# A change to a kernel

A Trainium2 kernel in Tile. Each change is traced through the code before it is run; then its result is given, and at the end why.

## The inputs

From the reference program:

~~~python
D_MODEL = 1024
BATCH = 1
SEQ = 256
DEPTH = 2
GRID_W = 64
CTX_LEN = 256
HEAD_DIM = 64
N_BRANCH = 4
BRANCH_W = 256
MLA_HEADS = 4
MLA_NOPE = 64
MLA_ROPE = 32
MLA_V = 64
MLA_Q_RANK = 256
MLA_KV_RANK = 256
ML_HEADS = 4
ML_HEAD_DIM = 64
ML_CHUNK = 128
WG_HEADS = 4
WG_KV_HEADS = 2
WINDOW = 128
Q_BLOCK = 128
FN_GROUPS = 4
FN_GROUP_W = 64
D_FF = 2816
ROPE_BASE = 10000.0
EPS = 1e-6
IN_SPLITS = (MLA_Q_RANK, MLA_KV_RANK, MLA_ROPE,
             ML_HEADS * ML_HEAD_DIM, ML_HEADS * ML_HEAD_DIM, ML_HEADS * ML_HEAD_DIM, ML_HEADS * ML_HEAD_DIM, 4 * ML_HEADS,
             WG_HEADS * HEAD_DIM, WG_KV_HEADS * HEAD_DIM, WG_KV_HEADS * HEAD_DIM,
             FN_GROUPS * FN_GROUP_W)
D_IN = sum(IN_SPLITS)
kernel_name = "hybrid_dit_mla_mlstm_swa_fnet"
_drawn_inputs = setup_inputs
def setup_inputs(seed: int = 0) -> dict:
    key = jax.random.key(seed)
    ks = jax.random.split(key, 32)
    f32 = jnp.float32
    L, D = DEPTH, D_MODEL
    def nrm(k, shape, scale=1.0):
        return jax.random.normal(k, shape, f32) * scale
    def gain(k, shape):
        return 1.0 + nrm(k, shape, 0.05)
    f_bias = jnp.linspace(3.0, 6.0, ML_HEADS, dtype=f32)
    b_ml_gates = jnp.concatenate([
        nrm(ks[14], (L, ML_HEADS), 0.1),
        f_bias + nrm(ks[15], (L, ML_HEADS), 0.1),
        nrm(ks[16], (L, ML_HEADS), 0.1),
        f_bias + nrm(ks[17], (L, ML_HEADS), 0.1)], axis=-1)
    return {
        "x": nrm(ks[0], (BATCH, SEQ, D)),
        "c": nrm(ks[1], (BATCH, D)),
        "ctx": nrm(ks[2], (BATCH, CTX_LEN, D)),
        "c_ctx": nrm(ks[3], (D,)),
        "w_mod": nrm(ks[4], (L, D, 6 * D), 0.5 * D ** -0.5),
        "b_mod": nrm(ks[5], (L, 6 * D), 0.02),
        "g_pre_mix": gain(ks[6], (L, D)),
        "g_post_mix": gain(ks[7], (L, D)),
        "g_pre_ffn": gain(ks[8], (L, D)),
        "g_post_ffn": gain(ks[9], (L, D)),
        "w_in": nrm(ks[10], (L, D, D_IN), D ** -0.5),
        "g_qa": gain(ks[11], (L, MLA_Q_RANK)),
        "w_uq": nrm(ks[12], (L, MLA_Q_RANK, MLA_HEADS * (MLA_NOPE + MLA_ROPE)), MLA_Q_RANK ** -0.5),
        "g_kva": gain(ks[13], (L, MLA_KV_RANK)),
        "w_ukv": nrm(ks[18], (L, MLA_KV_RANK, MLA_HEADS * (MLA_NOPE + MLA_V)), MLA_KV_RANK ** -0.5),
        "w_ml_conv": nrm(ks[19], (L, 3, 2 * ML_HEADS * ML_HEAD_DIM), 3 ** -0.5),
        "b_ml_gates": b_ml_gates,
        "wg_sink": nrm(ks[20], (L, WG_HEADS), 0.5),
        "w_gate": nrm(ks[21], (L, N_BRANCH, D, D), D ** -0.5),
        "b_gate": nrm(ks[22], (L, N_BRANCH, D), 0.02),
        "w_branch": nrm(ks[23], (L, N_BRANCH, BRANCH_W, D), BRANCH_W ** -0.5),
        "w_out": nrm(ks[24], (L, D, D), D ** -0.5),
        "w_up": nrm(ks[25], (L, D, 2 * D_FF), D ** -0.5),
        "w_ffn_conv": nrm(ks[26], (L, 3, D_FF), 3 ** -0.5),
        "b_ffn_conv": nrm(ks[27], (L, D_FF), 0.02),
        "w_down": nrm(ks[28], (L, D_FF, D), D_FF ** -0.5),
    }
def setup_inputs(seed=0):
    import zlib
    import numpy as np
    out = dict(_drawn_inputs(seed))
    spreads = {}
    factors = {'g_post_ffn': 2.732,
     'g_qa': 8.0,
     'g_kva': 8.0,
     'wg_sink': 8.0,
     'b_gate': 8.0,
     'b_ffn_conv': 7.67}
    for name, (base, spread) in spreads.items():
        noise = np.random.default_rng([zlib.crc32(name.encode()), seed]).standard_normal(out[name].shape)
        drawn = base * np.exp(spread * noise) if base else spread * noise
        out[name] = jnp.asarray(drawn.astype(out[name].dtype))
    for name, factor in factors.items():
        out[name] = (out[name] * factor).astype(out[name].dtype)
    return out
~~~

## The kernel

This version passes the check below. Parts that the changes do not touch are left out, as marked.

~~~python
from contextlib import ExitStack, nullcontext
import numpy as np
import concourse.bass as bass
import concourse.tile as tile
from concourse import mybir
from concourse._compat import with_exitstack
F32 = mybir.dt.float32
F32R = mybir.dt.float32r
BF16 = mybir.dt.bfloat16
I32 = mybir.dt.int32
AF = mybir.ActivationFunctionType
ALU = mybir.AluOpType
AX = mybir.AxisListType
D = 1024
KT = D // 128
SEQ = 256
CTX = 256
T = CTX + SEQ
NT = T // 128
L = 2
D_FF = 2816
NF = D_FF // 128
GRID_W = 64
EPS = 1e-6
BIG = 1e30
MLA_SCALE = 96.0 ** -0.5
WG_SCALE = 0.125
V_BMOD, V_GPRE, V_GPOST, V_GPREF, V_GPOSTF = 0, 48, 56, 64, 72
V_GQA, V_GKVA, V_MLCONV, V_BGATE = 80, 82, 84, 96
V_FCONV, V_FB, V_MLB, V_SINK, V_N = 128, 194, 216, 232, 236
C_ID, C_ONE, C_DFT, C_CC, C_CS = 0, 128, 256, 768, 896
C_WCOS, C_WSIN, C_MCOS, C_MSIN = 1024, 1280, 1536, 1792
C_TU, C_TL, C_K = 2048, 2176, 2304
C_MASK, C_N = 2304, 2816
WMAX = 1024
FG = (8, 7, 7)
NA, NB = 432, 256
KA, KB = 2, 4
AHEAD = 2
# ... lines 40 to 55 left out
    def tables(nf):
        inv = (np.float32(10000.0) ** (-np.arange(nf, dtype=np.float32) / np.float32(nf))).astype(np.float32)
        cos, sin = [], []
        for pos in (row, col):
            a = (inv[:, None] * pos[None, :]).astype(np.float32)
            cos += [np.cos(a.astype(np.float64))] * 2
            sin += [-np.sin(a.astype(np.float64)), np.sin(a.astype(np.float64))]
        return np.concatenate(cos), np.concatenate(sin)
# ... lines 64 to 77 left out
def fm(a):
    return np.swapaxes(a.reshape(a.shape[:-1] + (-1, 128)), -1, -2)
def tiles_fm(w):
    l, k, m = w.shape
    return w.reshape(l, k // 128, 128, m // 128, 128).transpose(0, 3, 2, 1, 4).reshape(l, m // 128, 128, -1)
def pack(x, c, ctx, c_ctx, w_mod, b_mod, g_pre_mix, g_post_mix, g_pre_ffn, g_post_ffn,
         w_in, g_qa, w_uq, g_kva, w_ukv, w_ml_conv, b_ml_gates, wg_sink,
         w_gate, b_gate, w_branch, w_out, w_up, w_ffn_conv, b_ffn_conv, w_down):
    A = {}
# ... lines 87 to 109 left out
        A[n] = t.reshape(L, KT, 128, -1).transpose(0, 2, 1, 3).reshape(L, 128, -1)
# ... lines 111 to 123 left out
    up = tiles_fm(w_up).reshape(L, 2, NF, 128, 1024)
# ... lines 125 to 127 left out
class Net:
    def __init__(self, ctx, tc, A, dbg=None):
        self.tc, self.nc, self.A, self.dbg = tc, tc.nc, A, dbg
        pool = lambda n, **k: ctx.enter_context(tc.tile_pool(name=n, **k))
        self.cp = pool("cp", bufs=1)
        self.wp = pool("wp", bufs=3)
        self.up = pool("up", bufs=16)
        self.hp = pool("hp", bufs=16)
        self.tp = pool("tp", bufs=6)
        self.sp = pool("sp", bufs=3)
        self.dp = pool("dp", bufs=2, space=bass.MemoryType.DRAM)
        self.ps = pool("ps", bufs=4, space=bass.MemoryType.PSUM)
        self.n = 0
    def nm(self, s):
        self.n += 1
        return f"{s}_{self.n}"
    def u(self, shape, dt=F32):
        return self.up.tile([128] + list(shape), dt, tag="u", name=self.nm("u"))
    def t2(self, shape, dt=F32, tag="t2", bufs=None):
        tag = {"kwg": "kr", "P": "pp", "PT": "pp", "ytm": "pp", "dg": "pp", "yt": "pp", "cv": "pp"}.get(tag, tag)
        bufs = {"t2": 8, "rs": 2, "kr": 2, "pp": 5, "tg": 2}[tag]
        return self.tp.tile([128] + list(shape), dt, tag=tag, name=self.nm(tag), bufs=bufs)
    def sm(self, shape, tag, dt=F32, bufs=3):
        return self.sp.tile([128] + list(shape), dt, tag=tag, name=self.nm(tag), bufs=bufs)
    def pg(self, shape):
        return self.ps.tile([128] + list(shape), F32, tag="g", name=self.nm("pg"), bufs=3)
    def pa(self, shape):
        return self.ps.tile([128] + list(shape), F32, tag="a", name=self.nm("pa"), bufs=5)
    def pf(self, shape):
        self.turn = not getattr(self, "turn", False)
        return self.pa(shape) if self.turn else self.pg(shape)
    def weights(self, src, cols, ahead=False):
        nc = self.nc
        st = self.wp.tile([128, WMAX], F32, tag="st", name=self.nm("st"))
        if ahead:
            hi, lo = self.u([WMAX], F32R), self.u([WMAX], F32R)
        else:
            hi = self.wp.tile([128, WMAX], F32R, tag="wh", name=self.nm("wh"))
            lo = self.wp.tile([128, WMAX], F32R, tag="wl", name=self.nm("wl"))
        nc.sync.dma_start(out=st[:, :cols], in_=src)
        held = self.held > 0
        self.held -= 1
        with self.tc.issue_after(self.act) if held else nullcontext():
            nc.scalar.copy(hi[:, :cols], st[:, :cols])
        with self.tc.issue_after(self.res) if held else nullcontext():
            (nc.gpsimd if ahead or held else nc.vector).tensor_tensor(lo[:, :cols], st[:, :cols], hi.bitcast(F32)[:, :cols], op=ALU.subtract)
        return hi, lo
    def mm3_steps(self, out, pairs, n=None):
        mm = self.nc.tensor.matmul
        n = n or len(pairs)
        for i, (ah, al, bh, bl) in enumerate(pairs):
            mm(out, ah, bh, start=i == 0, stop=False)
            mm(out, ah, bl, start=False, stop=False)
            mm(out, al, bh, start=False, stop=i == n - 1)
            yield 3 * bh.shape[-1]
    def mm3(self, out, pairs):
        for _ in self.mm3_steps(out, pairs):
            pass
    def gemm_steps(self, out, w, x, cols, k0=0, m=128, ms=128, off=0):
        wh, wl = w
        pairs = []
        for k, (xh, xl) in enumerate(x):
            s = slice(off + (k0 + k) * ms, off + (k0 + k) * ms + m)
            pairs.append((wh[:, s], wl[:, s], xh[:, cols], xl[:, cols]))
        return self.mm3_steps(out, pairs)
    def gemm(self, *args, **kw):
        for _ in self.gemm_steps(*args, **kw):
            pass
    def fill(self, us):
        self.owed = min(self.owed, 0) + us * 2400
        while self.owed > 0 and self.fillers:
            try:
                self.owed -= next(self.fillers[0])
            except StopIteration:
                self.fillers.pop(0)
    def finish(self, f):
        while f in self.fillers:
            self.fill(1)
        self.owed = 0
    def gemm_tm(self, outs, x, ws, n, kg):
        steps = []
        for tt, out in outs:
            cols = slice(tt * 128, tt * 128 + 128)
            pairs = []
            for k, (xh, xl) in enumerate(x):
                s = slice((k % kg) * n, (k % kg) * n + n)
                pairs.append((k // kg, s, xh[:, cols], xl[:, cols]))
            steps.append(self.mm3_steps(out, ((xh, xl, ws[i][0][:, s], ws[i][1][:, s]) for i, s, xh, xl in pairs), len(pairs)))
        return zip(*steps, strict=True)
    def split(self, hi, lo, src, scale=None):
        nc = self.nc
        if scale is None:
            nc.scalar.copy(hi, src)
            nc.vector.tensor_tensor(lo, src, hi.bitcast(F32), op=ALU.subtract)
        else:
            nc.scalar.activation(hi, src, AF.Copy, scale=scale)
            nc.vector.scalar_tensor_tensor(lo, src, scale, hi.bitcast(F32), op0=ALU.mult, op1=ALU.subtract)
    def stack_q(self, dst, src, cols):
        nc = self.nc
        for i in range(2):
            own, oth = slice(64 * i, 64 * i + 64), slice(64 - 64 * i, 128 - 64 * i)
            nc.scalar.copy(dst[own, i, cols], src[own, cols])
            nc.vector.tensor_tensor(dst[oth, i, cols], src[own, cols], dst.bitcast(F32)[own, i, cols], op=ALU.subtract)
    def stack_k(self, hi, lo, src, cols):
        nc = self.nc
        for i in range(2):
            own, oth = slice(64 * i, 64 * i + 64), slice(64 - 64 * i, 128 - 64 * i)
            nc.scalar.copy(hi[own, i, cols], src[own, cols])
            nc.scalar.copy(hi[oth, i, cols], src[own, cols])
            nc.vector.tensor_tensor(lo[own, cols], src[own, cols], hi.bitcast(F32)[own, i, cols], op=ALU.subtract)
# ... lines 238 to 254 left out
    def spread(self, r):
        n = r.shape[-1]
        ps = self.pa([T])
        for j in range(n):
            self.nc.tensor.transpose(ps[:, j * 128:j * 128 + 128], r[:, j:j + 1].to_broadcast([128, 128]), self.ident)
        return ps[:, :n * 128]
    def sums(self, out, parts, n):
        prev = None
        for j in range(n):
            for i, p in enumerate(parts):
                ins = self.nc.tensor.matmul(out[:, j:j + 1], p[:, j * 128:j * 128 + 128], self.one[:, 0:1], start=i == 0, stop=i == len(parts) - 1)
                if i == 0:
                    self.chain(ins, prev)
            prev = (ins.ins if hasattr(ins, "ins") else ins).name
    def squares(self, tiles, cols):
        nc = self.nc
        w = cols.stop - cols.start
        part = []
        for i in range(0, len(tiles), 2):
            a, b = self.t2([w]), self.t2([w])
            nc.scalar.activation(a, tiles[i][:, cols], AF.Square)
            nc.scalar.activation(b, tiles[i + 1][:, cols], AF.Square)
            nc.vector.tensor_tensor(a, a, b, op=ALU.add)
            part.append(a)
        return part
    def rstd(self, tiles, cols, room):
        n = (cols.stop - cols.start) // 128
        part = self.squares(tiles, cols)
        room()
        ps = self.pa([NT])
        self.sums(ps, part, n)
        v = self.sm([16], "nv", bufs=1)[:, :n]
        self.nc.vector.tensor_scalar(v, ps[:, :n], 1.0 / (128 * len(tiles)), EPS, op0=ALU.mult, op1=ALU.add)
        return self.spread(self.rsqrt(v))
    def new_pair(self):
        return tuple(self.hp.tile([128, T], F32R, tag="h", name=self.nm(n)) for n in ("hh", "hl"))
    def new_h(self):
        return [self.new_pair() for _ in range(KT)]
    def modulate(self, h, m, c0, r, Am, Bm, vector=False):
        nc = self.nc
        oc = slice(c0, T)
        hi, lo = h[m]
        t = self.t2([T])
        nc.vector.tensor_tensor(t[:, oc], self.x[m][:, oc], r, op=ALU.mult)
        for cs, b in self.streams(c0):
            a, s = Am[:, m, b:b + 1], Bm[:, m, b:b + 1]
            nc.scalar.activation(hi[:, cs], t[:, cs], AF.Identity, scale=a, bias=s)
            if vector:
                nc.vector.tensor_scalar(t[:, cs], t[:, cs], a, s, op0=ALU.mult, op1=ALU.add)
            else:
                nc.scalar.activation(t[:, cs], t[:, cs], AF.Identity, scale=a, bias=s)
        nc.vector.tensor_tensor(lo[:, oc], t[:, oc], hi.bitcast(F32)[:, oc], op=ALU.subtract)
    def post_tile(self, src, m, c0, G, more):
        nc = self.nc
        oc = slice(c0, T)
        yg = self.acc[:, m, oc]
        new = [self.t2([T])[:, oc] for _ in range(3 if more else 1)]
        nc.scalar.activation(new[0], src[:, oc], AF.Square)
        for cs, b in self.streams(c0):
            act = nc.scalar.activation(self.acc[:, m, cs], src[:, cs], AF.Identity, scale=G[:, m, b:b + 1])
        if more:
            act = nc.scalar.activation(new[2], yg, AF.Square)
            nc.vector.tensor_tensor(new[1], self.x[m][:, oc], yg, op=ALU.mult)
        if m == 0:
            self.run3 = new
        elif m < KT - 1:
            for a, b in zip(self.run3, new):
                nc.vector.tensor_tensor(a, a, b, op=ALU.add)
        else:
            self.last3 = new
            self.act = getattr(act, "ins", act)
            self.held = 3
    def post_sums(self, parts, first):
        for i, p in parts:
            o = self.s12[32 * i - 32:32 * i] if i else self.s0
            self.nc.tensor.matmul(o[:, :p.shape[-1]], self.one[:, :o.shape[0]], p, start=first, stop=not first)
    def post_runs(self):
        self.s0, self.s12 = self.pa([T]), self.pa([T])
        self.post_sums(enumerate(self.run3), True)
    def fold(self, ps, w):
        p = ps.shape[0]
        tr = self.t2([w])[:p]
        self.nc.vector.transpose(tr, ps[:, :w])
        return tr.rearrange("p (j r) -> p j r", r=32)[:, :, 0]
    def unfold(self, r):
        J = r.shape[-1]
        o = self.t2([T], tag="rs")[:, :32 * J]
        self.nc.vector.transpose(o.rearrange("p (j r) -> p j r", r=32), r.unsqueeze(2).to_broadcast([128, J, 32]))
        return o
    def post_end(self, c0, more):
        nc = self.nc
        w = T - c0
        J = w // 32
        small = lambda t: self.sm([16], t, bufs=1)[:, :J]
        v, p, q, r4 = small("nv"), small("np"), small("nq"), small("nr")
        v2 = self.xms[0:32, c0 // 32:]
        parts = list(enumerate(self.last3))
        self.fill(0.4)
        self.post_sums(parts[:1], False)
        self.post_sums(parts[1:], False)
        self.fill(4)
        with self.tc.manual_schedule(engines={mybir.EngineType.DVE}):
            nc.vector.tensor_scalar(v, self.fold(self.s0, w), 1.0 / D, EPS, op0=ALU.mult, op1=ALU.add)
            if not more:
                return self.unfold(self.rsqrt(v)), None
            s, rb = [], []
            r = self.rsqrt(v, lambda: s.append(self.fold(self.s12[0:64], w)))
            s = s[0]
            nc.vector.tensor_tensor(p[32:64], s[32:64], r[32:64], op=ALU.mult)
            nc.vector.scalar_tensor_tensor(q[0:32], s[0:32], 2.0, p[32:64], op0=ALU.mult, op1=ALU.add)
            nc.vector.tensor_tensor(q[0:32], q[0:32], r[0:32], op=ALU.mult)
            nc.vector.scalar_tensor_tensor(v2, q[0:32], 1.0 / D, v2, op0=ALU.mult, op1=ALU.add)
            r2 = self.rsqrt(v2, lambda: rb.append(self.unfold(r)))
            for i in range(4):
                nc.vector.tensor_copy(r4[32 * i:32 * i + 32], r2)
            rx = self.unfold(r4)
        return rb[0], rx
    def residual(self, m, c0, rb, eng=None):
        eng = eng or self.nc.vector
        oc = slice(c0, T)
        t = self.t2([T])
        eng.tensor_tensor(t[:, oc], self.acc[:, m, oc], rb, op=ALU.mult)
        ins = eng.tensor_tensor(self.x[m][:, oc], self.x[m][:, oc], t[:, oc], op=ALU.add)
        if m == 0:
            self.res = getattr(ins, "ins", ins)
    def streams(self, c0):
        return [(slice(s, s + 256), 1 if s == 0 else 0) for s in (0, 256) if s >= c0]
    def new_pair(self):
        return tuple(self.hp.tile([128, T], F32R, tag="h", name=self.nm(n)) for n in ("hh", "hl"))
    def new_h(self):
        return [self.new_pair() for _ in range(KT)]
    def load_x(self, c0, queue=None):
        nc = self.nc
        self.x = []
        for m in range(0, KT, 2):
            t = self.u([2, T])
            (queue or nc.gpsimd).dma_start(out=t[:, :, c0:], in_=self.xd[:, m:m + 2, c0:])
            self.x += [t[:, 0], t[:, 1]]
    def start(self):
        nc, A = self.nc, self.A
        self.k = self.cp.tile([128, C_K], F32, tag="k", name="k")
        self.vec = [self.cp.tile([128, V_N], F32, tag=f"vec{l}", name=f"vec{l}") for l in range(L)]
        cin = self.cp.tile([128, 16], F32, tag="cin", name="cin")
        self.xms = self.cp.tile([128, T // 32], F32, tag="xms", name="xms")
        self.cs = self.cp.tile([128, KT, 32], F32, tag="cs", name="cs")
        nc.sync.dma_start(out=cin, in_=A["c"])
        nc.sync.dma_start(out=self.vec[0], in_=A["vecs"][0])
        nc.sync.dma_start(out=self.k[:, :256], in_=A["consts"][:, :256])
        self.xd = A["x"]
        self.load_x(0, nc.sync)
        nc.vector.memset(self.cs, 0.0)
        nc.scalar.activation(self.cs[:, :, 0:2], cin.rearrange("p (k t) -> p k t", t=2), AF.Silu)
        self.one = self.k[:, C_ONE:C_ONE + 128]
        self.ident = self.k[:, C_ID:C_ID + 128]
    def start2(self):
        nc, A = self.nc, self.A
        nc.sync.dma_start(out=self.k[:, 256:], in_=A["consts"][:, 256:C_K])
        wm = self.t2([T])
        nc.sync.dma_start(out=wm, in_=A["consts"][:, C_MASK:C_MASK + 512])
        for l in range(1, L):
            nc.sync.dma_start(out=self.vec[l], in_=A["vecs"][l])
        self.sel = self.cp.tile([128, 8], F32R, tag="sel", name="sel")
        nc.gpsimd.memset(self.sel.bitcast(F32), 0.0)
        for i in range(3):
            nc.vector.tensor_copy(self.sel[32 * i:32 * i + 8], self.ident[0:8, 0:8])
        self.idb = self.cp.tile([128, 128], BF16, tag="idb", name="idb")
        self.masks = self.cp.tile([128, 4, 128], BF16, tag="masks", name="masks")
        nc.vector.tensor_copy(self.idb, self.ident)
        nc.vector.tensor_copy(self.masks, wm.rearrange("p (a b) -> p a b", a=4))
    def kc(self, o, n, p=slice(0, 128)):
        return self.k[p, o:o + n]
    def mod_rounds(self, l, rounds, first, rest, pre):
        nc = self.nc
        if rounds[0] == 0:
            self.mods[l] = self.cp.tile([128, 48, 2], F32, tag=f"mod{l}", name=f"mod{l}")
        mods = self.mods[l]
        steps = [(r, k) for r in rounds for k in range(KT)]
        loaded = []
        def load(r, k, queue):
            st = self.u([4, 256])
            queue.dma_start(out=st, in_=self.A["wmod"][l, r, k].rearrange("p (g n) -> p g n", g=4))
            loaded.append(st)
        for rk in steps[:pre]:
            load(*rk, first)
        yield 0
        b = self.vec[l][:, V_BMOD:V_BMOD + 48].unsqueeze(2).to_broadcast([128, 48, 2])
        for i, (r, k) in enumerate(steps):
            if i + pre < len(steps):
                load(*steps[i + pre], rest)
            if k == 0:
                ps = self.pa([256])
            st = loaded.pop(0)
            for g in range(4):
                nc.tensor.matmul(ps[32 * g:32 * g + 32], self.cs[:, k], st[:, g], start=k == 0, stop=k == KT - 1)
            if k == KT - 1:
                tr = self.t2([256], tag="kr")
                nc.vector.transpose(tr, ps)
                src = tr.rearrange("p (t c) -> p t c", c=32)[:, :, 0:2]
                if r < 2:
                    src = src.rearrange("p (s m) t -> p s m t", s=2)
                    for s in range(2):
                        o = slice(8 * s + 4 * r, 8 * s + 4 * r + 4)
                        nc.vector.tensor_tensor(mods[:, o], src[:, s], b[:, o], op=ALU.add)
                else:
                    o = slice(8 * r, 8 * r + 8)
                    nc.vector.tensor_tensor(mods[:, o], src, b[:, o], op=ALU.add)
            yield 1200
    def gain(self, l, seg, vcol, plus_one, name, ms=(0, KT), o=None):
        nc = self.nc
        if o is None:
            o = self.cp.tile([128, KT, 2], F32, tag=f"{name}{l}", name=f"{name}{l}")
        n = ms[1] - ms[0]
        g = self.vec[l][:, vcol + ms[0]:vcol + ms[1]].unsqueeze(2).to_broadcast([128, n, 2])
        src = self.mods[l][:, seg * 8 + ms[0]:seg * 8 + ms[1]]
        dst = o[:, ms[0]:ms[1]]
        if plus_one:
            nc.vector.scalar_tensor_tensor(dst, src, 1.0, g, op0=ALU.add, op1=ALU.mult)
        else:
            nc.vector.tensor_tensor(dst, src, g, op=ALU.mult)
        return o
    def shift(self, l, seg):
        return self.mods[l][:, seg * 8:seg * 8 + 8]
    def rope(self, dst, src, cos, sin, perm):
        nc = self.nc
        n = dst.shape[0]
        b = dst.base_partition() if hasattr(dst, "base_partition") else None
        w = dst.shape[-1]
        full = self.t2([w])
        t = full[self.rows]
        nc.vector.stream_shuffle(t, src, perm)
        nc.vector.tensor_tensor(t, t, sin, op=ALU.mult)
        nc.vector.tensor_tensor(dst, src, cos, op=ALU.mult)
        nc.vector.tensor_tensor(dst, dst, t, op=ALU.add)
    def win(self, l, t, h, cols):
        w = self.weights(self.A["win"][l, t], 1024)
        ps = self.pg([T])
        self.gemm(ps[:, cols], w, h, cols)
        return ps
    def win_steps(self, l, t, h, cols):
        w = self.weights(self.A["win"][l, t], 1024)
        ps = self.pg([T])
        yield from self.gemm_steps(ps[:, cols], w, h, cols)
        return ps
    def tm_weights(self, l, i, ahead=False):
        name, n, kg, i = ("wta", NA, KA, i) if i < 4 else ("wtb", NB, KB, i - 4)
        return self.weights(self.A[name][l][:, kg * i * n:kg * (i + 1) * n], kg * n, ahead)
    def tm_start(self, h):
        self.tm = [self.pf([T]) for _ in range(NT)]
        self.tm_steps = self.gemm_tm([(tt, ps[:, :NA]) for tt, ps in enumerate(self.tm)], h, self.wtm, NA, KA)
    def token_major(self, l, h, c0):
        nc = self.nc
        self.vml = self.u([NT, 4, 65])
        self.vwg = self.cp.tile([128, NT, 2, 65], F32, tag="vwg", name=self.nm("vwg"))
        self.gt = self.cp.tile([128, NT, 16], F32, tag="gt", name=self.nm("gt"))
# ... lines 509 to 513 left out
        for _ in self.tm_steps:
            pass
        for tt, ps in enumerate(self.tm):
# ... lines 517 to 526 left out
    def newy(self):
        return self.u([2, T], F32R), self.u([2, T], F32R)
# ... lines 529 to 533 left out
        for si, (cs, _) in enumerate(self.streams(c0)):
# ... lines 535 to 556 left out
    def chain(self, ins, prev):
        if prev is not None:
            self.tc.add_manual_dep(ins.ins if hasattr(ins, "ins") else ins, prev, mybir.DependencyInfo(
                mybir.DependencyClass.NoSync, mybir.DependencyReason.DATA), reason="one accumulation at a time in a bank")
    def pv(self, O, j, lhs, rhs, prev):
        n = len(lhs)
        for i in range(n):
            ins = self.nc.tensor.matmul(O[:, j], lhs[i], rhs[i], start=i == 0, stop=i == n - 1)
            if i == 0:
                self.chain(ins, prev)
        return (ins.ins if hasattr(ins, "ins") else ins).name
    def to_fm(self, ytm, tt, y, mul=None):
        nc = self.nc
        yh, yl = y
        cs = slice(tt * 128, tt * 128 + 128)
        ps = self.pa([2, 128])
        for f in range(2):
            nc.tensor.transpose(ps[:, f], ytm[:, f * 128:f * 128 + 128], self.ident)
        if mul is not None:
            t = self.t2([2, 128])
            nc.vector.tensor_tensor(t, ps, mul[:, :, cs], op=ALU.mult)
            ps = t
        self.split(yh[:, :, cs], yl[:, :, cs], ps)
    def attend(self, tts, score, v_of, scale, y, room, sinks=None, masks=None):
        nc = self.nc
        tiles = {}
        def scores(tt, h):
            n = T if tt >= 2 else CTX
            S = self.pa([T])
# ... lines 586 to 598 left out
            P = self.t2([T], tag="P")
# ... lines 600 to 605 left out
        def turn(tt, h, S, P):
            n = T if tt >= 2 else CTX
            for j in range(n // 128):
                nc.tensor.transpose(S[:, j * 128:j * 128 + 128], P[:, j * 128:j * 128 + 128], self.ident)
            PT = self.t2([T], tag="PT")
            if h % 2:
                nc.scalar.copy(PT[:, :n], S[:, :n])
            else:
                nc.vector.tensor_copy(PT[:, :n], S[:, :n])
            return PT
# ... lines 616 to 637 left out
        for it in items + [None] * 3:
# ... lines 639 to 649 left out
            a = new
    def normed(self, l, src, cols, g, r):
        hi, lo = self.newy()
        for i in range(2):
            self.nc.vector.scalar_tensor_tensor(src[:, i, cols], src[:, i, cols], self.vec[l][:, g + i:g + i + 1], r, op0=ALU.mult, op1=ALU.mult)
            self.split(hi[:, i, cols], lo[:, i, cols], src[:, i, cols])
        return [(hi[:, i], lo[:, i]) for i in range(2)]
    def mla(self, l, h, c0):
        nc = self.nc
        allc = slice(0, T)
        oc = slice(c0, T)
        vec = self.vec[l]
# ... lines 662 to 665 left out
        def queries():
            for i in range(2):
                ps = self.win(l, i, h, oc)
                nc.scalar.copy(cq[:, i, oc], ps[:, oc])
# ... lines 670 to 680 left out
        kr = self.t2([T], tag="kr")[0:96]
# ... lines 682 to 685 left out
        K = [self.u([2, T]) for _ in range(2)]
        V = self.u([NT, 4, 65])
# ... lines 688 to 704 left out
        Q = [self.u([2, T]) for _ in range(2)]
# ... lines 706 to 716 left out
        room = (1.5, 1.5) if c0 == 0 else (1.2, 1.2)
# ... lines 718 to 721 left out
    def window_qk(self, l, h, c0):
        nc = self.nc
        allc, oc = slice(0, T), slice(c0, T)
# ... lines 725 to 727 left out
        def roped(ps, c0):
            t = self.t2([T])
            if c0 == 0:
                nc.scalar.copy(t[:, :CTX], ps[:, :CTX])
            self.rope(t[:, CTX:], ps[:, CTX:], cos, sin, perm)
            return t
        KH, KL = self.u([2, T], F32R), self.t2([T], F32R, tag="kwg")
        ps = yield from self.win_steps(l, 12, h, allc)
        self.stack_k(KH, KL, roped(ps, 0), allc)
        Q = [self.u([2, T], F32R) for _ in range(2)]
# ... lines 738 to 741 left out
    def window(self, l, h, c0):
        nc = self.nc
        Q, KH, KL = self.wqk
# ... lines 745 to 749 left out
        room = (1.5, 1.5) if c0 == 0 else (1.2, 1.2)
# ... lines 751 to 754 left out
    def conv3(self, dst, ps, segs, w, bias=None):
        nc = self.nc
        kw = {} if bias is None else {"bias": bias}
        cs = slice(segs[0].start, segs[-1].stop)
        n = len(segs)
        nc.scalar.activation(dst[:, cs], ps[:, cs], AF.Identity, scale=w[1], **kw)
        d = dst[:, cs].rearrange("p (s t) -> p s t", s=n)
        p = ps[:, cs].rearrange("p (s t) -> p s t", s=n)
        nc.vector.scalar_tensor_tensor(d[:, :, 1:], p[:, :, :255], w[0], d[:, :, 1:], op0=ALU.mult, op1=ALU.add)
        nc.vector.scalar_tensor_tensor(d[:, :, :255], p[:, :, 1:], w[2], d[:, :, :255], op0=ALU.mult, op1=ALU.add)
    def mlstm_gates(self, l):
        nc = self.nc
        sm = lambda tag: self.cp.tile([128, NT, 8], F32, tag=tag, name=self.nm(tag))
# ... lines 768 to 779 left out
        steps = [
            (pc[:, 0], tu, lf[:, :, 0:4]),
            (pc[:, 0, 1:4], one, bc(0, 0, 3)),
            (pc[:, 0, 2:4], one, bc(1, 0, 2)),
            (pc[:, 0, 3:4], one, bc(2, 0, 1)),
            (pc[:, 1], tl, lf[:, :, 4:8]),
# ... lines 786 to 806 left out
        MM = self.u([2, T])
        M = [MM[0:8, d] for d in range(2)]
# ... lines 809 to 820 left out
        P = self.u([2, T], F32R)
# ... lines 822 to 829 left out
        E = sm("gE")
        nc.scalar.activation(E, m, AF.Exp, scale=-1.0)
        return b, P, E
    def mlstm_qk(self, l, h, c0):
# ... lines 834 to 836 left out
        Q, KH, KL = [], [], None
        segs_q = [cs for cs, _ in self.streams(c0)]
        segs_k = [cs for cs, _ in self.streams(0)]
        for i in range(4):
# ... lines 841 to 848 left out
            if i == 2:
                KL = self.u([2, T], F32R)
# ... lines 851 to 858 left out
    def mlstm_og(self, l, h, c0):
        nc = self.nc
        oc = slice(c0, T)
        og = self.og = self.u([2, T])
        for i in range(2):
            ps = yield from self.win_steps(l, 8 + i, h, oc)
            nc.scalar.activation(og[:, i, oc], ps[:, oc], AF.Tanh, scale=0.5)
            nc.vector.tensor_scalar(og[:, i, oc], og[:, i, oc], 0.5, 0.5, op0=ALU.mult, op1=ALU.add)
    def mlstm(self, l, h, c0):
        nc = self.nc
        allc, oc = slice(0, T), slice(c0, T)
# ... lines 870 to 874 left out
        def wcols(W, d, j, a, c):
            o = 256 * (j // 2)
            return W[d][j // 2][:, j % 2, a * 128 - o:c * 128 - o]
        def decays(hd):
            W = [[self.u([2, T])] for _ in range(2)]
# ... lines 880 to 925 left out
        def values(hd, W):
            parts = []
            for d in range(2):
                O = self.pa([NT, 65])
# ... lines 930 to 950 left out
        Q, KH, KL = self.mlqk
        room = (4.0, 0.5, 2.0) if ctx_out else (2.0, 0.5, 1.0)
        self.fill(3)
        W = decays(0)
        for hd in range(4):
# ... lines 956 to 959 left out
            if hd < 3:
                W = decays(hd + 1)
# ... lines 962 to 968 left out
        return y
    def merge(self, l, s, h, y, c0, first):
        nc = self.nc
        oc = slice(c0, T)
# ... lines 973 to 990 left out
    def mixer(self, l, h, c0):
        nc = self.nc
        oc = slice(c0, T)
        self.acc = self.cp.tile([128, KT, T], F32, tag="acc", name=self.nm("acc"))
        self.hb = self.sm([32], "hb")
        nc.vector.tensor_scalar(self.hb, self.vec[l][:, V_BGATE:V_BGATE + 32], 0.5, None, op0=ALU.mult)
        self.token_major(l, h, c0)
        yf, ya = self.mla(l, h, c0)
        self.fillers += [self.mlstm_og(l, h, c0), self.merge(l, 0, h, ya, c0, False)]
        ym = self.mlstm(l, h, c0)
        self.fillers.append(self.merge(l, 1, h, ym, c0, False))
        yw = self.window(l, h, c0)
        self.fillers.append(self.merge(l, 2, h, yw, c0, False))
        self.finish(self.fillers[-1])
        if self.dbg:
            for n, y in (("yf", yf), ("ya", ya), ("ym", ym), ("yw", yw)):
                for i, p in enumerate("hl"):
                    self.dbg(f"{n}{p}{l}", y[i].bitcast(F32)[:, :, oc])
        al = []
        for m in range(KT):
            a = self.new_pair()
            self.split(a[0][:, oc], a[1][:, oc], self.acc[:, m, oc], scale=0.5)
            al.append(a)
        return al
    def project(self, l, al, c0, G):
        oc = slice(c0, T)
        self.ahead = [[None, None] for _ in range(AHEAD)]
        for m in range(KT):
            w = self.weights(self.A["wout"][l, m], 1024)
            i = KT - 2 - 2 * AHEAD
            if i <= m < KT - 2:
                self.ahead[(m - i) // 2][(m - i) % 2] = self.weights(self.A["wup"][l, (m - i) // 2, (m - i) % 2], 1024, True)
            ps = self.pf([T])
            for k, _ in enumerate(self.gemm_steps(ps[:, oc], w, al, oc)):
                if m == KT - 1 and k == KT - 2:
                    self.post_runs()
            self.post_tile(ps, m, c0, G, True)
    def ffn_up(self, l, h, j, g, segs):
        nc = self.nc
        vec = self.vec[l]
        oc = slice(segs[0].start, segs[-1].stop)
        if j == 0:
            self.first = [[self.pf([T]) for _ in w] for w in self.ahead]
            steps = [self.gemm_steps(p[:, oc], w, h, oc) for ps, ws in zip(self.first, self.ahead) for p, w in zip(ps, ws)]
            for _ in zip(*steps, strict=True):
                self.fill(0.5)
# ... lines 1037 to 1051 left out
    def ffn(self, l, h, c0, more):
        nc = self.nc
        oc = slice(c0, T)
        segs = [cs for cs, _ in self.streams(c0)]
        self.acc = self.cp.tile([128, KT, T], F32, tag="acc", name=self.nm("acc"))
        j0 = 0
        for n in FG:
            g = []
            for j in range(j0, j0 + n):
                g.append(self.u([2, T], F32R))
                self.ffn_up(l, h, j, g[-1], segs)
                if j == AHEAD - 1 and self.fillers:
                    self.finish(self.fillers[-1])
            if j0 == 0:
                G = self.gain(l, 5, V_GPOSTF, False, "G2")
            if j0 + n == NF:
                self.load_x(c0)
            for m in range(KT):
                ps = self.pf([T])
                w = self.weights(self.A["wdn"][l, m][:, 128 * j0:128 * (j0 + n)], 128 * n)
                for k, _ in enumerate(self.gemm_steps(ps[:, oc], w, [(t[:, 0], t[:, 1]) for t in g], oc)):
                    if j0 + n == NF and m == KT - 1 and k == n - 2:
                        self.post_runs()
                y = self.acc[:, m]
                if j0 == 0:
                    nc.scalar.copy(y[:, oc], ps[:, oc])
                else:
                    nc.vector.tensor_tensor(y[:, oc], y[:, oc], ps[:, oc], op=ALU.add)
                if j0 + n == NF:
                    self.post_tile(y, m, c0, G, more)
            j0 += n
    def between(self, n=1):
        for _ in range(n):
            while self.queue:
                try:
                    next(self.queue[0])
                    break
                except StopIteration:
                    self.queue.pop(0)
    def run(self):
        nc = self.nc
        self.start()
        self.queue, self.fillers, self.owed, self.held, self.mods = [], [], 0, 0, {}
        part = self.squares(self.x, slice(0, T))
        ps = self.pa([T])
        for i, p in enumerate(part):
            nc.tensor.matmul(ps, self.one, p, start=i == 0, stop=i == len(part) - 1)
        nc.vector.tensor_scalar(self.xms, self.fold(ps, T), 1.0 / D, EPS, op0=ALU.mult, op1=ALU.add)
        rb = self.unfold(self.rsqrt(self.xms))
        h = self.new_h()
        A = None
        self.wtm = []
        mod = self.mod_rounds(0, (0, 1), nc.sync, nc.sync, 8)
        next(mod)
        for r in range(2):
            for k in range(KT):
                next(mod)
                if r == 1 and 3 < k:
                    next(self.tm_steps)
            ms = (4 * r, 4 * r + 4)
            A, B = self.gain(0, 1, V_GPRE, True, "A1", ms, A), self.shift(0, 0)
            self.wtm += [self.tm_weights(0, i, i >= 3) for i in ((0, 1), (2, 3, 4))[r]]
            for m in range(*ms):
                self.modulate(h, m, 0, rb, A, B, True)
            if r == 0:
                self.tm_start(h)
        self.start2()
        self.queue = [self.mod_rounds(0, (2, 3, 4, 5), nc.gpsimd, nc.gpsimd, 1)]
        for l in range(L):
            last = l == L - 1
            c0 = CTX if last else 0
            if self.dbg:
                for k in range(KT):
                    self.dbg(f"hh{l}_{k}", h[k][0].bitcast(F32))
            al = self.mixer(l, h, c0)
            while self.queue:
                self.between()
            self.fillers = [self.mod_rounds(1, (4, 5) if last else (0, 1), nc.gpsimd, nc.sync, 8)]
            G = self.gain(l, 2, V_GPOST, False, "G1")
            self.load_x(c0)
            next(self.fillers[0])
            self.project(l, al, c0, G)
            h = self.new_h()
            rb, rx = self.post_end(c0, True)
            if last:
                self.fill(0.49 * KT)
            A, B = self.gain(l, 4, V_GPREF, True, "A2"), self.shift(l, 3)
            self.xd = self.dp.tile([128, KT, T], F32, tag="xd", name=self.nm("xd"))
            for m in range(KT):
                self.residual(m, c0, rb, nc.gpsimd if m == 0 else None)
                nc.gpsimd.dma_start(out=self.xd[:, m, c0:], in_=self.x[m][:, c0:])
                self.modulate(h, m, c0, rx, A, B)
            self.ffn(l, h, c0, not last)
            if not last:
                self.wtm = [self.tm_weights(l + 1, i, True) for i in range(2)]
                self.fillers = [self.mod_rounds(1, (2, 3), nc.gpsimd, nc.sync, 8)]
            rb, rx = self.post_end(c0, not last)
            if not last:
                A, B = self.gain(l + 1, 1, V_GPRE, True, "A1"), self.shift(l + 1, 0)
                h = self.new_h()
            self.xd = self.dp.tile([128, KT, T], F32, tag="xd", name=self.nm("xd"))
            for m in range(KT):
                self.residual(m, c0, rb, nc.gpsimd if m == 0 and not last else None)
                if last:
                    nc.sync.dma_start(out=self.A["out"][m], in_=self.x[m][:, CTX:])
                else:
                    nc.gpsimd.dma_start(out=self.xd[:, m, CTX:], in_=self.x[m][:, CTX:])
                    self.modulate(h, m, c0, rx, A, B)
                    if m == 0:
                        self.wtm += [self.tm_weights(l + 1, i) for i in (2, 3, 4)]
            if not last:
                self.tm_start(h)
                for _ in range(KT):
                    next(self.tm_steps)
                    self.fill(0.5)
                self.finish(self.fillers[-1] if self.fillers else None)
@with_exitstack
def tile_net(ctx: ExitStack, tc: tile.TileContext, A, dbg=None):
    with tc.manual_schedule(engines={mybir.EngineType.PE}):
        Net(ctx, tc, A, dbg).run()
def kernel(**inputs):
    import concourse.bacc as bacc
    from concourse.bass_utils import run_bass_kernel_spmd
    arrays = pack(**{k: np.asarray(v) for k, v in inputs.items()})
    nc = bacc.Bacc("TRN2", target_bir_lowering=False, num_devices=1)
    A = {k: nc.dram_tensor(k, v.shape, mybir.dt.from_np(v.dtype), kind="ExternalInput").ap() for k, v in arrays.items()}
    A["out"] = nc.dram_tensor("out", (KT, 128, SEQ), F32, kind="ExternalOutput").ap()
    with tile.TileContext(nc) as tc:
        tile_net(tc, A)
    r = run_bass_kernel_spmd(nc, [arrays], core_ids=[0])
    out = r.results[0]["out"]
    return np.ascontiguousarray(out.reshape(D, SEQ).T[None])
~~~

## The check

Each version is built for the chip and then run in the instruction-level simulator with its race detector on. The run must end, and the outputs must be finite and agree with the reference within bounds. A version can fail by a data race, a semaphore race, a deadlock, NaN or inf, wrong values, a read of memory that it has not written, or a refusal by the build. The simulator fills memory that was never written with NaN and refuses most reads of bytes that still belong to an earlier tile. Tile gives a tile its slot at its first write; tiles of one tag take their slots in the order in which the code first writes them, while other ready work may be reordered; a deadlock over slots is found when the kernel is built.

## Change 1, to the kernel above

~~~diff
--- before.py
+++ after.py
@@ -423,42 +423,44 @@
         nc.vector.tensor_copy(self.masks, wm.rearrange("p (a b) -> p a b", a=4))
     def kc(self, o, n, p=slice(0, 128)):
         return self.k[p, o:o + n]
-    def mod_rounds(self, l, rounds, first, rest, pre):
+    def mod_rounds(self, l, rounds, queue):
         nc = self.nc
         if rounds[0] == 0:
             self.mods[l] = self.cp.tile([128, 48, 2], F32, tag=f"mod{l}", name=f"mod{l}")
         mods = self.mods[l]
-        steps = [(r, k) for r in rounds for k in range(KT)]
+        todo = [(r, k) for r in rounds for k in range(KT)]
         loaded = []
-        def load(r, k, queue):
-            st = self.u([4, 256])
-            queue.dma_start(out=st, in_=self.A["wmod"][l, r, k].rearrange("p (g n) -> p g n", g=4))
-            loaded.append(st)
-        for rk in steps[:pre]:
-            load(*rk, first)
-        yield 0
-        b = self.vec[l][:, V_BMOD:V_BMOD + 48].unsqueeze(2).to_broadcast([128, 48, 2])
-        for i, (r, k) in enumerate(steps):
-            if i + pre < len(steps):
-                load(*steps[i + pre], rest)
-            if k == 0:
-                ps = self.pa([256])
-            st = loaded.pop(0)
-            for g in range(4):
-                nc.tensor.matmul(ps[32 * g:32 * g + 32], self.cs[:, k], st[:, g], start=k == 0, stop=k == KT - 1)
-            if k == KT - 1:
-                tr = self.t2([256], tag="kr")
-                nc.vector.transpose(tr, ps)
-                src = tr.rearrange("p (t c) -> p t c", c=32)[:, :, 0:2]
-                if r < 2:
-                    src = src.rearrange("p (s m) t -> p s m t", s=2)
-                    for s in range(2):
-                        o = slice(8 * s + 4 * r, 8 * s + 4 * r + 4)
-                        nc.vector.tensor_tensor(mods[:, o], src[:, s], b[:, o], op=ALU.add)
-                else:
-                    o = slice(8 * r, 8 * r + 8)
-                    nc.vector.tensor_tensor(mods[:, o], src, b[:, o], op=ALU.add)
-            yield 1200
+        def load():
+            if todo:
+                r, k = todo.pop(0)
+                st = self.u([4, 256])
+                queue.dma_start(out=st, in_=self.A["wmod"][l, r, k].rearrange("p (g n) -> p g n", g=4))
+                loaded.append((r, k, st))
+        def steps():
+            b = self.vec[l][:, V_BMOD:V_BMOD + 48].unsqueeze(2).to_broadcast([128, 48, 2])
+            while loaded or todo:
+                if not loaded:
+                    load()
+                r, k, st = loaded.pop(0)
+                if k == 0:
+                    ps = self.pa([256])
+                for g in range(4):
+                    nc.tensor.matmul(ps[32 * g:32 * g + 32], self.cs[:, k], st[:, g], start=k == 0, stop=k == KT - 1)
+                if k == KT - 1:
+                    tr = self.t2([256], tag="kr")
+                    nc.vector.transpose(tr, ps)
+                    src = tr.rearrange("p (t c) -> p t c", c=32)[:, :, 0:2]
+                    if r < 2:
+                        src = src.rearrange("p (s m) t -> p s m t", s=2)
+                        for s in range(2):
+                            o = slice(8 * s + 4 * r, 8 * s + 4 * r + 4)
+                            nc.vector.tensor_tensor(mods[:, o], src[:, s], b[:, o], op=ALU.add)
+                    else:
+                        o = slice(8 * r, 8 * r + 8)
+                        nc.vector.tensor_tensor(mods[:, o], src, b[:, o], op=ALU.add)
+                load()
+                yield 1200
+        return steps(), load
     def gain(self, l, seg, vcol, plus_one, name, ms=(0, KT), o=None):
         nc = self.nc
         if o is None:
@@ -1012,11 +1014,12 @@
             self.split(a[0][:, oc], a[1][:, oc], self.acc[:, m, oc], scale=0.5)
             al.append(a)
         return al
-    def project(self, l, al, c0, G):
+    def project(self, l, al, c0, G, load):
         oc = slice(c0, T)
         self.ahead = [[None, None] for _ in range(AHEAD)]
         for m in range(KT):
             w = self.weights(self.A["wout"][l, m], 1024)
+            load()
             i = KT - 2 - 2 * AHEAD
             if i <= m < KT - 2:
                 self.ahead[(m - i) // 2][(m - i) % 2] = self.weights(self.A["wup"][l, (m - i) // 2, (m - i) % 2], 1024, True)
@@ -1101,8 +1104,9 @@
         h = self.new_h()
         A = None
         self.wtm = []
-        mod = self.mod_rounds(0, (0, 1), nc.sync, nc.sync, 8)
-        next(mod)
+        mod, load = self.mod_rounds(0, (0, 1), nc.sync)
+        for _ in range(8):
+            load()
         for r in range(2):
             for k in range(KT):
                 next(mod)
@@ -1116,7 +1120,8 @@
             if r == 0:
                 self.tm_start(h)
         self.start2()
-        self.queue = [self.mod_rounds(0, (2, 3, 4, 5), nc.gpsimd, nc.gpsimd, 1)]
+        mod, load = self.mod_rounds(0, (2, 3, 4, 5), nc.gpsimd)
+        self.queue = [mod]
         for l in range(L):
             last = l == L - 1
             c0 = CTX if last else 0
@@ -1126,45 +1131,53 @@
             al = self.mixer(l, h, c0)
             while self.queue:
                 self.between()
-            self.fillers = [self.mod_rounds(1, (4, 5) if last else (0, 1), nc.gpsimd, nc.sync, 8)]
-            G = self.gain(l, 2, V_GPOST, False, "G1")
-            self.load_x(c0)
-            next(self.fillers[0])
-            self.project(l, al, c0, G)
+            mod, load = self.mod_rounds(1, (4, 5) if last else (0, 1), nc.sync)
+            self.fillers = [mod]
+            with self.tc.manual_schedule(engines={mybir.EngineType.SP}):
+                h = self.channel(l, al, c0, load)
+    def channel(self, l, al, c0, load):
+        nc = self.nc
+        last = l == L - 1
+        G = self.gain(l, 2, V_GPOST, False, "G1")
+        self.load_x(c0)
+        self.project(l, al, c0, G, load)
+        h = self.new_h()
+        rb, rx = self.post_end(c0, True)
+        if last:
+            self.fill(0.49 * KT)
+        A, B = self.gain(l, 4, V_GPREF, True, "A2"), self.shift(l, 3)
+        self.xd = self.dp.tile([128, KT, T], F32, tag="xd", name=self.nm("xd"))
+        for m in range(KT):
+            self.residual(m, c0, rb, nc.gpsimd if m == 0 else None)
+            nc.gpsimd.dma_start(out=self.xd[:, m, c0:], in_=self.x[m][:, c0:])
+            self.modulate(h, m, c0, rx, A, B)
+        self.ffn(l, h, c0, not last)
+        if not last:
+            self.wtm = [self.tm_weights(l + 1, i, True) for i in range(2)]
+            mod, load = self.mod_rounds(1, (2, 3), nc.sync)
+            self.fillers = [mod]
+            load()
+        rb, rx = self.post_end(c0, not last)
+        if not last:
+            A, B = self.gain(l + 1, 1, V_GPRE, True, "A1"), self.shift(l + 1, 0)
             h = self.new_h()
-            rb, rx = self.post_end(c0, True)
+        self.xd = self.dp.tile([128, KT, T], F32, tag="xd", name=self.nm("xd"))
+        for m in range(KT):
+            self.residual(m, c0, rb, nc.gpsimd if m == 0 and not last else None)
             if last:
-                self.fill(0.49 * KT)
-            A, B = self.gain(l, 4, V_GPREF, True, "A2"), self.shift(l, 3)
-            self.xd = self.dp.tile([128, KT, T], F32, tag="xd", name=self.nm("xd"))
-            for m in range(KT):
-                self.residual(m, c0, rb, nc.gpsimd if m == 0 else None)
-                nc.gpsimd.dma_start(out=self.xd[:, m, c0:], in_=self.x[m][:, c0:])
+                nc.sync.dma_start(out=self.A["out"][m], in_=self.x[m][:, CTX:])
+            else:
+                nc.gpsimd.dma_start(out=self.xd[:, m, CTX:], in_=self.x[m][:, CTX:])
                 self.modulate(h, m, c0, rx, A, B)
-            self.ffn(l, h, c0, not last)
-            if not last:
-                self.wtm = [self.tm_weights(l + 1, i, True) for i in range(2)]
-                self.fillers = [self.mod_rounds(1, (2, 3), nc.gpsimd, nc.sync, 8)]
-            rb, rx = self.post_end(c0, not last)
-            if not last:
-                A, B = self.gain(l + 1, 1, V_GPRE, True, "A1"), self.shift(l + 1, 0)
-                h = self.new_h()
-            self.xd = self.dp.tile([128, KT, T], F32, tag="xd", name=self.nm("xd"))
-            for m in range(KT):
-                self.residual(m, c0, rb, nc.gpsimd if m == 0 and not last else None)
-                if last:
-                    nc.sync.dma_start(out=self.A["out"][m], in_=self.x[m][:, CTX:])
-                else:
-                    nc.gpsimd.dma_start(out=self.xd[:, m, CTX:], in_=self.x[m][:, CTX:])
-                    self.modulate(h, m, c0, rx, A, B)
-                    if m == 0:
-                        self.wtm += [self.tm_weights(l + 1, i) for i in (2, 3, 4)]
-            if not last:
-                self.tm_start(h)
-                for _ in range(KT):
-                    next(self.tm_steps)
-                    self.fill(0.5)
-                self.finish(self.fillers[-1] if self.fillers else None)
+                if m == 0:
+                    self.wtm += [self.tm_weights(l + 1, i) for i in (2, 3, 4)]
+        if not last:
+            self.tm_start(h)
+            for _ in range(KT):
+                next(self.tm_steps)
+                self.fill(0.5)
+            self.finish(self.fillers[-1] if self.fillers else None)
+        return h
 @with_exitstack
 def tile_net(ctx: ExitStack, tc: tile.TileContext, A, dbg=None):
     with tc.manual_schedule(engines={mybir.EngineType.PE}):
~~~

### Trace

**Step 1. The diff, hunk by hunk.**
- `mod_rounds`: the signature becomes `(l, rounds, queue)`. It returns a generator `steps()` and a closure `load`. It touches tag `u` (`self.u([4, 256])`), a `pa([256])` bank and tag `kr`.
- `project`: takes `load` and calls it once per `m`, between the `wout` DMA and the ahead `wup` DMA.
- `run`, first rounds: eight `load()` calls replace `next(mod)`; all are on `nc.sync`.
- `run`, queue: rounds 2 to 5 of layer 0 go on `nc.gpsimd`, with no preload.
- `run`, layer loop: the second half moves into `channel`, under `manual_schedule(engines={mybir.EngineType.SP})`. The fillers' loads move from gpsimd and sync to `nc.sync` only.
- `channel`: project, post_end, residuals, ffn and the next layer's start. The filler for rounds (2, 3) gets one early `load()` instead of eight.

**Step 2. Does the new generator compute the same rounds?** `todo` has (r, k) with k from 0 to 7.
- First rounds: 16 entries, of which 8 are preloaded. Trip 0 pops (0,0), takes `ps`, runs four matmuls and calls `load()` for (1,0). Trip 7 has k = 7, so it transposes and adds the bias for r = 0. Trip 8 pops (1,0) and takes a new `ps`. Trip 15 finds `todo` empty, so `load()` does nothing, and then it yields.
- `ps` lives in the generator frame from k = 0 to k = 7, as before. `b` is now built at the first `next`, after `self.vec[0]` has its DMA in `start`.
- Values agree.

**Step 3. Is each `next` still matched?** The removed `yield 0` was consumed by the removed `next(mod)`. The loop calls `next(mod)` 2 × 8 = 16 times, against 16 yields. For the queue, the first trip has `loaded` empty, and `if not loaded: load()` fills it before `loaded.pop(0)`. No empty pop occurs.

**Step 4. Names.** `self.mods[l]` is now created when `mod_rounds` is called, not at the first `next`. For layer 1 that is the call with rounds (0, 1) in layer 0; rounds (2, 3) and (4, 5) find it there. `h` returns from `channel`. `self.xd`, `self.wtm` and `self.fillers` are attributes. `G`, `A`, `B` are local to `channel` or set again there. Nothing is unbound.

**Step 5. Slots of tag `u` in layer 0's `project`.** The pool is `pool("up", bufs=16)`, and `u` passes no other count. Suppose every slot from the mixer is free. First writes, in code order:
- `load_x(0)`: four tiles `self.u([2, T])`, count 4.
- m = 0: mod load 0, count 5. m = 1: mod load 1, count 6.
- m = 2: mod load 2, count 7; then, since `i = KT - 2 - 2 * AHEAD` = 2, the ahead weights take `hi, lo = self.u([WMAX], F32R), self.u([WMAX], F32R)`, count 9.
- m = 3: load 3, ahead pair, count 12.
- m = 4: load 4, ahead pair, count 15.
- m = 5: load 5, count 16; the ahead pair asks for 17 and 18.
- m = 6: load 6 asks for 19. m = 7: load 7 asks for 20.

**Step 6. Which of the first 16 can be released before the gemm of m = 7?**
- The x tiles: `post_tile` reads `self.x[m]` and `residual` reads and writes it. The residuals come after `post_end`. `load_x` packs two m per tile, so each of the four is read again in the residual loop.
- The ahead pairs: their readers are the gemms in `ffn_up` at j = 0, after `post_end`.
- The mod tiles: their readers are the matmuls in `steps()`. These run only through `fill`, which pulls `next(self.fillers[0])`. `project` calls `weights`, `load`, `pf`, `gemm_steps`, `post_runs` and `post_tile`; none calls `fill`. The first is `self.fill(0.4)` in `post_end`.

PE is under `manual_schedule` for the whole net, so those mod matmuls stand behind every project gemm. None of the 16 is released before the gemm of m = 7.

**Step 7. Was the demand of 20 not already there before the change?** It was: 4 + 8 + 8 = 20. In that version the eight mod loads came first, so the tiles beyond 16 were the ahead pairs of m = 4 and m = 5. Their staging tiles hold two of the three slots of tag `st`; the third lets w5, w6 and w7 pass one after another. Their writers are ACT and GpSimd copies, which need no place in front of w7 on SP. The PE could reach the fills, so the count alone is not a fault. What matters is who waits, and in front of what.

**Step 8. The order on SP now.** Inside `channel`, SP keeps code order. The tail of `project` on SP is: w5 into `st`, mod load 5, ahead 5 into `st`, w6 into `st`, mod load 6, w7 into `st`, mod load 7.
- The DMA of w6 can go: only ahead 5's staging tile is stuck, waiting for its `hi` and `lo`.
- Mod load 6 needs a `u` slot. It is the 19th, behind the ahead pair 17 and 18 of the same tag, so three releases are needed. Step 6 gives none before the gemm of m = 7. Even if it bypassed the pair, one release would be needed.
- The DMA of w7 comes after mod load 6 in SP's order. The gemm of m = 7 reads `hi` and `lo` made from w7.

The ring is: mod load 6 waits for a release by the mod matmuls; those stand on PE behind the gemm of m = 7; that gemm waits for w7; w7 stands on SP behind mod load 6.

**Step 9. Could something break the ring?** Using `load` for fewer tiles would, but `todo` holds 16 entries for (0, 1), so all eight calls load. `self.held` is not positive at the `weights` calls of layer 0's `project`, and it only alters engine and ordering of the copies. Left-out code of the mixer could only keep more `u` slots, not add slots. `post_runs` at m = 7 lies after most of that gemm and calls only `pa` and `post_sums`. The ring stays closed.

**Step 10. The remaining places.** In the ffn tail, one early `load()` for rounds (2, 3) lightens the tag. The output DMAs on SP in layer 1 follow all weights, so order costs nothing. The queue's gpsimd loads lie outside `channel`. The rounds (4, 5) of layer 1 repeat step 8's count with four x tiles, so they would meet the same ring. Operands and engines of the matmuls, transposes and DMAs are unchanged and remain legal.

**Step 11. Weighing.** The arithmetic and names hold. The fault met first is the slot cycle in layer 0's `project`, between SP's fixed order and PE's fixed order. It depends on no timing, and such a cycle over slots should be found when the kernel is built. The forecast is a deadlock.

Verdict before the run: it deadlocks (chance of passing: 4 in 100).

### Result

The version deadlocked.

~~~text
DeadlockException: Deadlock detected!
Tile u_913_4402 (needed by I-4405, InstTensorCopy from kernel.py::171) is waiting for a slot of tag 'u' of pool 'up' (bufs=16); all of that tag's slots are held by u_855_4150, u_856_4152, u_857_4154, u_858_4156, u_862_4164, u_870_4205, u_878_4249, u_880_4252, u_881_4253, u_889_4299, u_891_4302, u_892_4303, u_900_4349, u_902_4352, u_903_4353, u_911_4399.
If the tiles on a line above must be live at the same time, raise bufs= for their tag or give some of them another tag.
  line 1192, in kernel: with tile.TileContext(nc) as tc:
~~~

## Trying a fix

Steps 5, 6 and 8 found it. The message's sixteen holders, u_855 to u_911, match step 5's sixteen, and u_913 is the seventeenth, the `hi` of m = 5's ahead pair. The repair must fit preloads, x tiles and ahead pairs within `bufs=16`: 16 - 4 - 8 leaves four preloads.

~~~diff
--- before.py
+++ after.py
@@ -1020,5 +1020,6 @@
         for m in range(KT):
             w = self.weights(self.A["wout"][l, m], 1024)
-            load()
+            if m < KT // 2:
+                load()
             i = KT - 2 - 2 * AHEAD
             if i <= m < KT - 2:
~~~

With loads only at m = 0 to 3, `project` asks for 4 + 4 + 8 = 16 `u` slots, so w7 stands behind no stuck load on SP. Each later load in `steps()` follows a matmul that releases a slot. Layer 1 counts the same. The count is exact, with no spare slot, and a second ring between SP's and PE's fixed orders in the ffn tail could have been hidden; the one early load there makes that unlikely. Chance of passing: 85 in 100.

The patched version passed the check.

The run confirms that four preloads build and agree with the reference; the patched version was not run on a chip. The patch cures the fault: in front of w7 on SP, no load waits any more for a slot that is freed only after the gemm of m = 7. It gives up four of the eight preloads in each `project` call and leaves no `u` slot spare. SP still keeps code order, but the four loads taken out of each `project` call now come from `steps()`, behind w7. The try's "must" is stricter than the ring asks. An ahead pair may wait for its slots, as in the version before the change, because its copies do not stand on SP; what closes the ring is a mod load that waits in front of w7. Fitting everything into 16 slots is therefore enough, but the code does not require it. No other printed place needs mending.

## Why change 1 failed

Under a `manual_schedule` that lists its engine, a DMA that waits for a slot holds back every later DMA of that region on its queue. So no prefetch may stand in front of a weight load when its slot is freed only after that weight's gemm. The rule follows from SP's and PE's fixed code orders together with the `bufs` count. Before the change the demand was also 20, but the eight preloads came ahead of the ahead pairs, and SP was not held to code order.

On a chip. The build stops while the instructions are being ordered, so no program exists and nothing reaches a chip.

The trace in hindsight. The forecast was right. Steps 5, 6 and 8 decided it, and they hold. The message settles the count of slots but does not name the link through SP, which rests on the code; the pass with four preloads agrees with it. Step 9 set the left-out mixer code aside correctly, since no mixer tile is among the holders. Step 10 expected the same ring in layer 1; no run shows it by itself, and the patched version avoids it by the same cap. Step 10 is wrong that the engines of the DMAs are unchanged: as step 1 says, the fillers' first eight loads moved from `nc.gpsimd` to `nc.sync`, and only so can mod load 6 stand in front of w7 on SP.

To carry over. When a change puts a DMA queue under `manual_schedule` and moves prefetches between weight loads, count the tag's tiles that stay live until a later phase, and check that no prefetch without a slot stands ahead of a load which the releasing engine still needs.
